# A change to a kernel

A Trainium2 kernel in Tile for eight cores. Each change is traced through the code before it is run; then its result is given, and at the end why.

## The inputs

From the reference program:

~~~python
D_MODEL = 1024
BATCH = 1
SEQ = 1024
DEPTH = 1
GDN_HEADS = 4
GDN_HEAD_DIM = 128
GDN_WIDTH = GDN_HEADS * GDN_HEAD_DIM
GDN_CONV = 4
GDN_CHUNK = 64
NSA_Q_HEADS = 8
NSA_KV_HEADS = 2
NSA_HEAD_DIM = 64
NSA_WIDTH = NSA_Q_HEADS * NSA_HEAD_DIM
NSA_KV_WIDTH = NSA_KV_HEADS * NSA_HEAD_DIM
NSA_CMP_LEN = 32
NSA_CMP_STRIDE = 16
NSA_CMP_HIDDEN = 256
NSA_SEL_LEN = 64
NSA_TOPN = 16
NSA_WINDOW = 512
NSA_QBLOCK = 64
NSA_FORCE_SCORE = 1e4
NEG_INF = -1e30
MIX_WIDTH = GDN_WIDTH + NSA_WIDTH
IN_SIZES = (GDN_WIDTH, GDN_WIDTH, GDN_WIDTH, GDN_WIDTH, GDN_HEADS, GDN_HEADS,
            NSA_WIDTH, NSA_KV_WIDTH, NSA_KV_WIDTH, NSA_KV_WIDTH, NSA_KV_WIDTH,
            NSA_KV_WIDTH, NSA_KV_WIDTH, 3 * NSA_Q_HEADS)
IN_WIDTH = 4 * GDN_WIDTH + 2 * GDN_HEADS + NSA_WIDTH + 6 * NSA_KV_WIDTH + 3 * NSA_Q_HEADS
D_FF = 2816
LN_EPS = 1e-5
RMS_EPS = 1e-6
L2_EPS = 1e-6
DN_ALPHA = (2 * DEPTH) ** 0.25
DN_BETA = (8 * DEPTH) ** -0.25
~~~

The reference program's inputs, by name, type and shape, before any split over the cores:

~~~text
x: bfloat16 [1, 1024, 1024]
ln1_g: bfloat16 [1, 1024]
ln1_b: bfloat16 [1, 1024]
ffn1_wg: bfloat16 [1, 1024, 2816]
ffn1_wu: bfloat16 [1, 1024, 2816]
ffn1_wd: bfloat16 [1, 2816, 1024]
w_in: bfloat16 [1, 1024, 3360]
gdn_conv_w: bfloat16 [1, 4, 1536]
gdn_a_log: bfloat16 [1, 4]
gdn_dt_bias: bfloat16 [1, 4]
gdn_norm_w: bfloat16 [1, 128]
nsa_cmp_pos_k: bfloat16 [1, 32, 64]
nsa_cmp_pos_v: bfloat16 [1, 32, 64]
nsa_cmp_k_w1: bfloat16 [1, 2048, 256]
nsa_cmp_k_w2: bfloat16 [1, 256, 64]
nsa_cmp_v_w1: bfloat16 [1, 2048, 256]
nsa_cmp_v_w2: bfloat16 [1, 256, 64]
w_out: bfloat16 [1, 1024, 1024]
ln2_g: bfloat16 [1, 1024]
ln2_b: bfloat16 [1, 1024]
ffn2_wg: bfloat16 [1, 1024, 2816]
ffn2_wu: bfloat16 [1, 1024, 2816]
ffn2_wd: bfloat16 [1, 2816, 1024]
ln3_g: bfloat16 [1, 1024]
ln3_b: bfloat16 [1, 1024]
~~~

## The kernel

This version passes the check below. Parts that the changes do not touch are left out, as marked.

~~~python
import random
import numpy as np
import concourse.bass as bass
from concourse import mybir
from concourse.libnrt import PhysicalAddress, get_dma_mask_from_physical, logical_to_physical_core_id
from concourse.kernels.custom_comms.operand import DstId, remote_transfer
BF = mybir.dt.bfloat16
F32 = mybir.dt.float32
ACT = mybir.ActivationFunctionType
ALU = mybir.AluOpType
AX = mybir.AxisListType
NEG = -1e30
# ... lines 13 to 19 left out
        "ffn1_wu": (None, None, "hbm"),
        "ffn1_wd": (None, "hbm", None),
        "ffn2_wg": (None, None, "hbm"),
        "ffn2_wu": (None, None, "hbm"),
        "ffn2_wd": (None, "hbm", None),
    }
def _consts():
    import ml_dtypes
    bf = ml_dtypes.bfloat16
    i = np.arange(128)
    ident = np.eye(128)
    trimask = np.where(i[None, :] <= i[:, None], 0.0, NEG)
    trimask_t = trimask.T
    wmask = np.where(i[None, :] > i[:, None], 0.0, NEG)
    lev = []
    for b in (1, 2, 4, 8, 16, 32, 64):
        r, c = i[:, None], i[None, :]
        m = (r // (2 * b) == c // (2 * b)) & ((r // b) % 2 == 1) & ((c // b) % 2 == 0)
        lev.append(-m.T.astype(np.float64))
    cb = np.concatenate([ident, trimask, trimask_t, wmask, wmask.T] + lev, axis=1).astype(bf)
# ... lines 40 to 53 stand in the diff
        for s in range(4):
            wrow[c, 0, s] = 0.0 if c - 4 + s >= 0 else NEG
        wrow[c, 1] = 1.0
    return cb, U, mc.astype(bf), mct.astype(bf), krow.reshape(8, 2, -1).astype(bf), wrow.reshape(8, 2, -1).astype(bf)
class _Tile:
    count = 0
    def __init__(self, alloc, shape, tag, bufs, psum=False, space=None, eager=False, loose=False, early=False):
        _Tile.count += 1
        self.alloc, self.shape, self.tag, self.bufs, self.psum, self.space, self.eager, self.loose, self.early = alloc, tuple(shape), tag, bufs, psum, space, eager, loose, early
        self.key, self.real, self.ops, self.slot = f"{tag} {_Tile.count}", None, [], 0
class _View:
    def __init__(self, tile, chain=()):
        self.tile, self.chain = tile, chain
    def _add(self, f, idx=None):
        return _View(self.tile, self.chain + ((f, idx),))
    def __getitem__(self, idx):
        return self._add(lambda a: a[idx], idx)
    def rearrange(self, *a, **k):
        return self._add(lambda v: v.rearrange(*a, **k))
    def unsqueeze(self, *a):
# ... lines 74 to 76 left out
    def region(self):
        t = self.tile
        n = int(np.prod(t.shape[1:]))
        if not t.psum and self.chain and self.chain[0][1] is not None:
            try:
                ids = np.arange(t.shape[0] * n).reshape(t.shape)[self.chain[0][1]]
# ... lines 83 to 87 left out
    def free(self):
        ids = np.zeros(self.tile.shape, dtype=np.int8)
# ... lines 90 to 97 left out
        return int(np.prod(ids.shape[1:]))
# ... lines 99 to 109 left out
class _Op:
    def __init__(self, eng, fn, dur, lat):
        self.eng, self.fn, self.dur, self.lat = eng, fn, dur, lat
        self.preds, self.succs, self.tiles, self.after, self.inst = {}, [], [], [], None
        self.start = self.end = None
class _Recorder:
# ... lines 116 to 119 left out
    def region(self, ap):
# ... lines 121 to 123 left out
        try:
# ... lines 125 to 130 left out
            for s, n in reversed(dims[1:]):
                if s:
                    r, pos, size = 0, 0, 1
                    while n:
                        if n & 1:
                            r |= m << (pos * s)
                            pos += size
# ... lines 138 to 144 left out
    def add(self, op, writes, reads):
        for ap, w in [(a, True) for a in writes] + [(a, False) for a in reads]:
# ... lines 147 to 150 left out
            if isinstance(ap, _View):
                if ap.tile not in op.tiles:
                    op.tiles.append(ap.tile)
# ... lines 154 to 160 left out
                    ap.tile.ops.append(op)
        for ap, w in [(a, True) for a in writes] + [(a, False) for a in reads]:
            key, p0, p1, m = self.region(ap)
            self.hist.setdefault(key, []).append((op, p0, p1, m, w))
        self.ops.append(op)
        return op
    def run(self, issue):
        ops = self.ops
        for i, o in enumerate(ops):
            o.idx = i
            for a in o.after:
                o.preds[a] = True
        lat = lambda p, o, true: (p.lat if true else 0.0) + (0.0 if p.eng == o.eng else 1.6 if o.eng == "DMA" else self.SYNC)
        for o in ops:
            for p in o.preds:
                p.succs.append(o)
        deg, topo = {o: len(o.preds) for o in ops}, [o for o in ops if not o.preds]
        for o in topo:
            for s in o.succs:
                deg[s] -= 1
                if not deg[s]:
                    topo.append(s)
# ... lines 183 to 185 left out
        for o in ops:
            for v in o.tiles:
                if v.ops[0] is o:
                    queue.setdefault(v.tag, []).append(v)
        def plan(prio):
# ... lines 191 to 193 left out
            def ready(o):
                o.ready = max((p.end + lat(p, o, tr) for p, tr in o.preds.items()), default=0.0)
                avail.setdefault(o.eng, []).append(o)
# ... lines 197 to 202 left out
            def slot(o):
                t = 0.0
                for v in o.tiles:
# ... lines 206 to 213 left out
                    when, v.slot = min((vacant(u, o), i) for i, u in enumerate(tags.setdefault(v.tag, [None] * v.bufs)))
# ... lines 215 to 221 left out
            while len(order) < len(ops):
# ... lines 223 to 247 left out
                order.append(o)
# ... lines 249 to 269 left out
        for o in order:
            o.inst = o.fn()
            for a in o.after:
                issue(o.inst, a.inst)
        self.on, self.ops, self.hist = False, [], {}
class _Engine:
    def __init__(self, rec, real, name):
        self._r, self._real, self._name = rec, real, name
    def __getattr__(self, meth):
        f = getattr(self._real, meth)
        rec, eng = self._r, self._name
        def call(*a, **k):
# ... lines 282 to 285 left out
            pos = [x for x in a if _is_ap(x)]
            if "out" not in k:
                outs, pos = outs + pos[:1], pos[1:]
            reads = pos + rest
# ... lines 290 to 292 left out
            n = o.free() if isinstance(o, _View) else int(np.prod([x for x in o.shape[1:]]))
            if meth == "tensor_reduce":
                i = k["in_"]
                n = i.free() if isinstance(i, _View) else int(np.prod(list(i.shape)[1:]))
# ... lines 297 to 312 left out
        return call
# ... lines 314 to 319 left out
def kernel(tc, ins, outs):
# ... lines 321 to 330 left out
    with tc.manual_schedule(engines={mybir.EngineType.SP, mybir.EngineType.PE, mybir.EngineType.DVE, mybir.EngineType.Activation}), tc.sbuf_pool(name="wreg", bufs=1) as wp, tc.sbuf_pool(name="sb", bufs=1) as sb, \
# ... lines 332 to 334 left out
        def place(pool, base, phase, shape, dt, name, bufs=1):
            o = cur.get(phase, base)
            n = int(np.prod(shape[1:])) * mybir.dt.size(dt)
# ... lines 338 to 354 left out
        def nbank(name="pn", shape=(128, 512), dt=F32):
            return bank(name, shape, dt, "pn")
# ... lines 357 to 362 left out
        nc.sync.dma_start(out=pre["ffn1", "wg", 0][:], in_=ins["ffn1_wg"][0, :, 0:256].rearrange("(k p) f -> p k f", p=128))
# ... lines 364 to 368 left out
        nc.sync.dma_start(out=xo[:, 0, :], in_=ins["x"][0, bass.ds(half * 128, 128), :])
        nc.sync.dma_start(out=xo[:, 1, :], in_=ins["x"][0, bass.ds(128 - half * 128, 128), :])
        cb = sb.tile([128, 12 * 128], BF, name="cb")
        nc.scalar.dma_start(out=cb[:, 0:128], in_=cb_d[:, 0:128])
        ident = cb[:, 0:128]
# ... lines 374 to 377 left out
        def load_ffn(L, behind=None, between=lambda n: None):
            wg, wu, off = [], [], 0
            for n, (a, b) in enumerate(FC):
                for lst, nm in ((wg, "wg"), (wu, "wu")):
                    o, off = off, off + 8 * (b - a) * 2
                    if (L, nm, n) in pre:
                        lst.append(pre[L, nm, n])
                        continue
                    t = wp.tile([128, 8, b - a], BF, name=f"{L}{nm}{n}", offset=o)
                    dma = nc.sync.dma_start(out=t[:], in_=ins[f"{L}_{nm}"][0, :, a:b].rearrange("(k p) f -> p k f", p=128))
                    if behind is not None and len(wu) == 0 and len(wg) == 0:
                        after(dma, behind)
                    lst.append(t)
            wd = []
            for n, (a, b) in enumerate(((0, 6), (6, 11))):
                t = wp.tile([128, b - a, 1024], BF, name=f"{L}wd{n}", offset=off)
                off += (b - a) * 2048
                nc.sync.dma_start(out=t[:], in_=ins[f"{L}_wd"][0, a * 128:b * 128, :].rearrange("(k p) f -> p k f", p=128))
                wd.append(t)
            between(3)
# ... lines 398 to 410 stand in the diff
        for t in (kall[64:128, :, 0], kwin[64:128]):
            nc.gpsimd.memset(t, 0.0)
# ... lines 413 to 418 stand in the diff
            dma = nc.sync.dma_start
            if n == 3:
                dma(out=cb[:, 128:], in_=cb_d[:, 128:])
                dma(out=U[:], in_=U_d[:, :])
# ... lines 423 to 432 stand in the diff
        R2 = 67584
        off = R2
        CH = [(2056, 2568), (2568, 3360), (1536, 2048), (512, 1024), (0, 512), (1024, 1536)]
        xown = lambda k: x1T[:, k, :]
        win = []
        for n, (a, b) in enumerate(CH):
            t = wp.tile([128, 8, b - a], BF, name=f"win{n}", offset=off)
            off += 8 * (b - a) * 2
            win.append(t)
            rec.spaces[t.name] = (off - 8 * (b - a) * 2, off)
        def load_win(n, k=0, m=8):
            a, b = CH[n]
            return nc.sync.dma_start(out=win[n][:, k:m], in_=ins["w_in"][0, 128 * k:128 * m, a:b].rearrange("(k p) f -> p k f", p=128))
        def wcol(k, a, n):
            for i, (lo, hi) in enumerate(CH):
                if lo <= a and a + n <= hi:
                    return win[i][:, k, a - lo:a - lo + n]
            raise AssertionError
        lnp = {}
        def load_ln(nm, behind=None):
            for s in ("g", "b"):
                t = sb.tile([128, 1024], BF, name=f"{nm}{s}", tag=f"ln{s}")
                dma = nc.sync.dma_start(out=t[:], in_=ins[f"{nm}_{s}"][0:1, :].partition_broadcast(128))
                if behind is not None:
                    after(dma, behind)
                lnp[nm, s] = t
        def after(dma, inst):
            if isinstance(dma, _Op):
                dma.after.append(inst)
                return
            tc.add_manual_dep(dma.ins, inst.ins.name, mybir.DependencyInfo(mybir.DependencyClass.Sync, mybir.DependencyReason.DATA), reason="load pacing")
        wba = sb.tile([128, 8, 8], BF, name="wba")
        nc.sync.dma_start(out=wba[:], in_=ins["w_in"][0, :, 2048:2056].rearrange("(k p) f -> p k f", p=128))
        def behind(inst, first):
            tc.add_manual_dep(inst.ins, first.ins.name, mybir.DependencyInfo(mybir.DependencyClass.NoSync, mybir.DependencyReason.SCHED_ONLY), reason="order")
        load_win(1, 0, 3)
        kown = sb.tile([128, 2, 2, 128], BF, name="kown")
        nc.gpsimd.memset(kown[64:128], 0.0)
        nc.gpsimd.memset(kown[64:66], 1.0)
        nc.gpsimd.memset(kown[64:65], 0.0)
# ... lines 473 to 498 stand in the diff
            open_ = {}
            def up(f0, lo, hi):
                nf = min(2, 11 - f0)
                if f0 not in open_:
                    open_[f0] = (bank("pg", (128, 2, 2, 128)), bank("pu", (128, 2, 2, 128)))
                for lst, ps in zip((wg, wu), open_[f0]):
                    for j in range(nf):
                        t, o = fslice(lst, f0 + j)
                        for i, k in enumerate((4, 0, 5, 1, 6, 7, 2, 3)):
                            nc.tensor.matmul(ps[:, j, lo:hi], lhsT=t[:, k, o:o + 128], rhs=aT(k, lo, hi), start=(i == 0), stop=(i == 7))
                if hi == 2:
                    pg, pu = open_.pop(f0)
                    sg = rot.tile([128, 2, 2, 128], BF, name="sg", tag="sg")
                    nc.scalar.activation(sg[:, :nf], pg[:, :nf], ACT.Silu)
                    nc.vector.tensor_tensor(out=hT[:, f0:f0 + nf].rearrange("p f (a b) -> p f a b", a=2), in0=pu[:, :nf], in1=sg[:, :nf], op=ALU.mult)
            for f0 in range(0, 2 * early, 2):
                up(f0, 0, 1)
            for f0 in range(0, 2 * early, 2):
                up(f0, 1, 2)
                hook(f0)
            for f0 in range(2 * early, 11, 2):
                up(f0, 0, 2)
                hook(f0)
            ym = []
            for h in (1, 0):
                for n, (a, b) in enumerate(((0, 512), (512, 1024)) if h else PIECES):
                    py = nbank("py", (128, b - a))
                    for f in range(11):
                        w = wd[0][:, f] if f < 6 else wd[1][:, f - 6]
                        nc.tensor.matmul(py[:], lhsT=hT[:, f, h * 128:(h + 1) * 128], rhs=w[:, a:b], start=(f == 0), stop=(f == 10))
                    if h == 1:
# ... lines 530 to 536 stand in the diff
        xT = ovt(1, [128, 2, 8, 128], BF, "xT")
        for h in range(2):
            pt = bank("pt", (128, 8, 128), BF)
            for k in range(8):
                nc.tensor.transpose(pt[:, k, :], xo[:, h, k * 128:(k + 1) * 128], ident)
            cp2 = nc.vector.tensor_copy if h == 0 else nc.scalar.copy
            cp2(out=xT[:, h], in_=pt[:])
        hT1 = ovt(1, [128, 11, 256], BF, "hT1")
        yo = ovt(1, [128, 1024], BF, "yo")
        yr = ovt(1, [128, 1024], BF, "yr")
        def p2p(dst, transfers_of):
            with tc.collective(replica_groups=G8, shared_outs=[dst], sems=1, alternate_barrier_sems=True) as cc:
                recv = cc.sems[0]
                for arm in tc.SwitchCoreId([mybir.EngineType.Pool], n=128):
                    me = arm.logical % 8
                    base = arm.logical - me
                    trs = []
                    for (r, s_ap, d_ap) in transfers_of(me):
                        pd = logical_to_physical_core_id(base + r, arm.node_id_4, trn_type="TRN2")
                        m = get_dma_mask_from_physical(arm.pa.phys, pd)
                        pa = PhysicalAddress.from_phys(pd)
                        trs.append(remote_transfer(dst_ids=[DstId(rid=pa.rid, pnc=pa.pnc)], dma_engine_mask=m, remote_sem=recv.sem, src=s_ap, dst=d_ap))
                    cc.remote_dma_fused(trs)
                cc.wait_inc(recv, 16, acquire=[dst])
        ea = sb.tile([128, 4], F32, name="ea")
        xa = ovt(1, [128, 1024], F32, "xa")
# ... lines 563 to 568 stand in the diff
                nc.scalar.activation(ea[:], ga[:, 0:4], ACT.Exp)
            if f0 == 0:
                nc.vector.tensor_scalar(out=xa[:], in0=xo[:, 0, :], scalar1=2.0 * ALPHA, scalar2=None, op0=ALU.mult)
            if f0 == 10:
                nc.gpsimd.tensor_scalar(out=nwh[:], in0=nw[:], scalar1=0.5, scalar2=None, op0=ALU.mult)
            if f0 == 2:
                pcw = nbank("pcw", (128, 12, 4), BF)
# ... lines 576 to 590 stand in the diff
            st = rot.tile([128, 4, 6], F32, name="bnst", tag="bnst")
            for n, (a, b) in enumerate(PIECES):
                if halves is not None:
                    halves(n, a, b)
                for c in range(a, b, 256):
                    nc.vector.bn_stats(out=st[:, c // 256, :], in_=y(c, c + 256))
            mv = rot.tile([128, 2], F32, name="mv", tag="mv")
            nc.vector.bn_aggr(out=mv[:], in_=st[:])
            rs = rot.tile([128, 2], F32, name="rs", tag="rs")
            nc.vector.tensor_scalar(out=rs[:, 0:1], in0=mv[:, 1:2], scalar1=eps_of[nm], scalar2=None, op0=ALU.add)
            nc.gpsimd.tensor_tensor(out=rs[:, 0:1], in0=rs[:, 0:1], in1=mhalf[:, 0:1], op=ALU.pow)
            nc.vector.scalar_tensor_tensor(out=rs[:, 1:2], in0=mv[:, 0:1], scalar=-1.0, in1=rs[:, 0:1], op0=ALU.mult, op1=ALU.mult)
            xh = rot.tile([128, 1024], BF, name="xh", tag="xh", bufs=1)
            for e, a, b, f in cut:
                if e == "A":
                    nc.scalar.activation(xh[:, a:b], y(a, b), ACT.Identity, scale=rs[:, 0:1], bias=rs[:, 1:2])
                else:
                    nc.vector.tensor_scalar(out=xh[:, a:b], in0=y(a, b), scalar1=mv[:, 0:1], scalar2=rs[:, 0:1], op0=ALU.subtract, op1=ALU.mult)
                for g in f:
                    g(xh)
            return xh
        def affine(xbf, xh, nm):
            nc.vector.tensor_tensor(out=xbf[:], in0=xh[:], in1=lnp[nm, "g"][:], op=ALU.mult)
            nc.vector.tensor_tensor(out=xbf[:], in0=xbf[:], in1=lnp[nm, "b"][:], op=ALU.add)
        def affine_T(dst, xh, i):
            pts = {}
            for k in (4, 5, 0, 1, 6, 7, 3, 2):
                j = k if k in (2, 3) else k // 2 + 8
                if j not in pts:
                    pts[j] = (bank if k < 3 else nbank)("pt", (128, 2, 128), BF)
                pts[k] = pts[j][:, k % 2, :]
                nc.tensor.transpose(pts[k], xh[:, k * 128:(k + 1) * 128], ident)
            for k in (4, 0, 5, 1, 6, 7, 2, 3):
                g, b = lnT[:, i, k:k + 1], lnT[:, i + 1, k:k + 1]
                if k < 3:
                    nc.scalar.activation(dst(k), pts[k], ACT.Identity, scale=g, bias=b)
                else:
# ... lines 628 to 637 stand in the diff
        halo = ovt(2, [128, 10, 56], BF, "halo")
        nc.vector.memset(halk[:, 0], 0.0)
        nc.vector.memset(halo[:, 0], 0.0)
        nc.vector.memset(halo[:, 9], 0.0)
        kc2 = ovt(2, [128, 2, 3, 144], BF, "kc2")
        nc.gpsimd.memset(kc2[:], 0.0)
        x1T = sb.tile([128, 8, 128], BF, name="x1T")
        affine_T(lambda k: x1T[:, k, :], xh, 0)
        def allgather(pairs, sems=1):
            if not rec.on:
                return gather_now(pairs, sems)
            kb = sum(int(np.prod(list(s.shape))) for _, s in pairs) * 2 / 1024
            op = _Op("POOL", lambda: gather_now(pairs, sems), 0.3, 1.2 + kb * 8 / 350)
            op.what = "allgather"
            return rec.add(op, [d for d, _ in pairs], [s for _, s in pairs])
        def gather_now(pairs, sems):
            dsts_srcs = [(_get(d), _get(s)) for d, s in pairs]
            with tc.collective(replica_groups=G8, shared_outs=[d for d, _ in dsts_srcs], sems=sems) as cc:
                if sems > 1:
                    n = [cc.remote_dma_broadcast_einops(d, s, remote_sem=cc.sems[i], repeat="R p f -> S p R f") for i, (d, s) in enumerate(dsts_srcs)]
                    return [cc.wait_inc(cc.sems[i], n[i], acquire=[d]) for i, (d, _) in enumerate(dsts_srcs)][0]
# ... lines 659 to 684 left out
        for i, (c, n) in enumerate(((2048, 8), (3336, 24))):
# ... lines 686 to 693 left out
        def load_w1(kd):
            return nc.sync.dma_start(out=w1[:, kd], in_=ins[f"nsa_cmp_{'kv'[kd]}_w1"][0, :, :].rearrange("(p r) h -> r p h", r=128))
        nc.scalar.activation(tiny[:], sp[:, 0:1], ACT.Tanh)
        project(0, tails[:, 0:4])
        got = nc.vector.tensor_copy(out=raw[:, 4:8, 0:3], in_=halk[:, bass.ds(pid_v, 1)].rearrange("p o k t -> p (o k) t"))
        after(load_win(0), got_k)
        after(load_w1(0), got_k)
        def project_nq():
            pq = nbank("pq", (128, 4, 128))
# ... lines 703 to 705 left out
            qv = qT[0:64].rearrange("p v (j h) t -> p (v j) h t", h=2)
            for h in range(2):
                nc.scalar.mul(out=qv[:, :, h, :], in_=pq[h * 64:(h + 1) * 64], mul=0.125)
        def project_kcvc():
            pc = nbank("pc", (128, 2, 128))
            for kd, c in enumerate((2568, 2696)):
                for k in range(8):
                    nc.tensor.matmul(pc[:, kd, :], lhsT=wcol(k, c, 128), rhs=xown(k), start=(k == 0), stop=(k == 7))
            nc.vector.tensor_copy(out=hso[:, 24:56].rearrange("p (a b) -> p a b", b=16), in_=pc[:, :, 0:16])
            nc.vector.tensor_copy(out=rkc[:, :, 0:128], in_=pc[:])
        def project_kv(half):
          if half == 0:
            pk = bank("pk", (128, 2, 128))
            for i, c in enumerate((2824, 3080)):
                for k in range(8):
                    nc.tensor.matmul(pk[:, i, :], lhsT=wcol(k, c, 128), rhs=xown(k), start=(k == 0), stop=(k == 7))
            for kv in range(2):
                nc.vector.tensor_copy(out=kown[0:64, :, kv, :], in_=pk[kv * 64:(kv + 1) * 64, :, :])
          else:
            pv = bank("pv", (128, 2, 2, 64))
            for i, c in enumerate((2952, 3208)):
# ... lines 727 to 751 left out
        for r, w in enumerate((U, ones_b)):
# ... lines 753 to 764 left out
        def project_z():
            pz = nbank("pz")
# ... lines 767 to 792 left out
        ib = ident.unsqueeze(1).broadcast_to([128, 4, 128])
# ... lines 794 to 808 left out
        def gdn():
# ... lines 810 to 812 left out
            def decay(a):
                pE = bank("pE", (128, 4, 128))
                for h in range(4):
                    for i in range(3):
                        nc.tensor.matmul(pE[:, h, :], lhsT=v3[:, i, 4 * a + h:4 * a + h + 1].broadcast_to([128, 128]), rhs=ident, start=(i == 0), stop=False)
                    nc.tensor.matmul(pE[:, h, :], lhsT=ident, rhs=trimT, start=False, stop=True)
# ... lines 819 to 823 left out
            after(load_w1(1), allgather([(halo[:, 1:9], hso[:])]))
# ... lines 825 to 829 left out
            for h in range(4):
                nc.tensor.matmul(pbc[:, h, :], lhsT=rkb[:, h:h + 1].broadcast_to([128, 128]), rhs=ident, start=True, stop=True)
# ... lines 832 to 845 left out
            for l in range(7):
# ... lines 847 to 851 left out
                nB.append(t)
# ... lines 853 to 855 left out
            for a in range(2):
                px = bank("px", (128, 2, 128), BF)
                for h in range(2):
                    nc.tensor.transpose(px[:, h, :], XT[a][:, h, :], ident)
                x = mk["X"][a]()
                cp[a](x[:], px[:])
                X.append(x)
# ... lines 863 to 868 left out
            kd_ = mid([128, 4, 128], BF, "kd")()
# ... lines 870 to 872 left out
            def natural(c0):
                pn = nbank("pn", (128, 4, 128), BF)
                for h in range(4):
                    nc.tensor.transpose(pn[:, h, :], cv[:, c0 + h, :], ident)
                return pn
            def side(l):
# ... lines 879 to 882 left out
                if l == 2:
                    decay(1)
                    pm = nbank("pm", (128, 4, 128))
# ... lines 886 to 896 left out
            for l in range(1, 7):
                Z = []
                for a in range(2):
                    pz_ = bank("pZ", (128, 2, 128))
                    if a:
                        nc.tensor.matmul(pz_[:], lhsT=ident, rhs=ib[:, 0:2], start=True, stop=True)
# ... lines 903 to 909 left out
                    Z.append(z)
                yield 1
                nX, nXT = [], []
                for a in range(2):
                    if l < 6:
# ... lines 915 to 919 left out
                        nX.append(x)
# ... lines 921 to 925 left out
                    nXT.append(xt)
# ... lines 927 to 948 left out
            for h in range(4):
                nc.tensor.matmul(pQ[:, h, :], lhsT=nW[:, h, :], rhs=PT[:, h, :], start=True, stop=False)
                nc.tensor.matmul(pQ[:, h, :], lhsT=qe[:, h, :], rhs=ident, start=False, stop=True)
# ... lines 952 to 955 left out
            for a in range(2):
                nc.vector.memset(Sall[a][:, 0], 0.0)
                got = nc.vector.tensor_copy(out=Sall[a][:, 1], in_=mball[a][:, 0, 1])
            keep["got"] = got
# ... lines 960 to 970 left out
                nc.tensor.matmul(pOg[:, h, :], lhsT=PT[:, h, :], rhs=Us[:, h, :], start=True, stop=False)
                nc.tensor.matmul(pOg[:, h, :], lhsT=QS[:, h, :], rhs=So[:, h, :], start=False, stop=True)
            rq = sb.tile([128, 4], F32, name="rq")
            nc.vector.tensor_scalar(out=rq[:], in0=rn[:, 0], scalar1=float(128.0 ** -0.5), scalar2=None, op0=ALU.mult)
            osq = turn([128, 4, 128], BF, "osq", "osq", bufs=1)
            oss = sb.tile([128, 4], F32, name="oss")
            for h in range(4):
                nc.scalar.activation(osq[:, h, :], pOg[:, h, :], ACT.Square, scale=rq[:, h:h + 1], accum_out=oss[:, h:h + 1])
            nc.vector.tensor_scalar(out=oss[:], in0=oss[:], scalar1=1.0 / 128, scalar2=1e-6, op0=ALU.mult, op1=ALU.add)
            orr = sb.tile([128, 4, 1], F32, name="orr")
            nc.gpsimd.tensor_tensor(out=orr[:, :, 0], in0=oss[:], in1=mhalf[:, 0:4], op=ALU.pow)
            yield 2
            nc.vector.tensor_tensor(out=orr[:, :, 0], in0=orr[:, :, 0], in1=rq[:], op=ALU.mult)
            for h in range(4):
                nc.vector.scalar_tensor_tensor(out=ogd[:, h, :], in0=pOg[:, h, :], scalar=orr[:, h, :], in1=zs[:, h, :], op0=ALU.mult, op1=ALU.mult)
        onsa = sb.tile([128, 8, 64], BF, name="onsa")
        def branch_tiles(br, kv):
            if br == 1:
                return [(kown[:, 0, kv, :], vown[:, 0, kv, :], trim, trimT, 128)] + \
                       [(kall[:, j, 0, kv, :], vall[:, j, 0, kv, :], None, None, 128) for j in range(7)]
# ... lines 991 to 997 stand in the diff
        def maxima(kv, br):
            tl = branch_tiles(br, kv)
            n = len(tl)
            banks = [[(gq, i) for i in range(i0, i0 + 4)] for gq in range(4) for i0 in range(0, n - 3, 4)]
            if n % 4:
                banks.append([(gq, n - 1) for gq in range(4)])
            for part in banks:
                pS = nbank("pS", (128, 4, 128))
                for s, (gq, i) in enumerate(part):
                    kt, vt, mq, mk_, _ = tl[i]
                    nc.tensor.matmul(pS[:, s, :], lhsT=qT[:, kv, gq, :], rhs=kt, start=True, stop=(mq is None))
                    if mq is not None:
                        nc.tensor.matmul(pS[:, s, :], lhsT=ident, rhs=mq, start=False, stop=True)
                gq, i = part[0]
                dst = mx[:, kv, gq, br - 1, i:i + 4] if part[1][0] == gq else mx[:, kv, :, br - 1, i]
# ... lines 1013 to 1033 stand in the diff
            return qa
        def finish(br, kv, po):
            cf = turn([128, 4, 1], F32, "cf", "cf")
            nc.vector.tensor_scalar(out=cf[:, :, 0], in0=po[:, :, 64], scalar1=1e-30, scalar2=None, op0=ALU.max)
            nc.vector.reciprocal(out=cf[:], in_=cf[:])
            nc.vector.tensor_tensor(out=cf[:, :, 0], in0=cf[:, :, 0], in1=gate[:, br, kv], op=ALU.mult)
            ob = turn([128, 4, 64], F32, "ob", "ob", bufs=3)
            nc.vector.tensor_tensor(out=ob[:], in0=po[:, :, 0:64], in1=cf[:].broadcast_to([128, 4, 64]), op=ALU.mult)
            if kv in obs:
                last = len(obs[kv][1]) == 2
                dst = onsa[:, 4 * kv:4 * kv + 4, :] if last else ob[:]
                nc.vector.tensor_tensor(out=dst, in0=obs[kv][0][:], in1=ob[:], op=ALU.add)
            obs[kv] = (ob, obs.get(kv, (None, []))[1] + [br])
        def attend(order):
            steps = [(o, i) for o in order for i in range(len(branch_tiles(*o)))]
            D = 2
            qas, pes, pos_ = {}, {}, {}
            for s in range(len(steps) + D):
                if s + 1 < len(steps) + 1 and s < len(steps):
                    for nx in (s, s + 1):
                        if nx < len(steps) and steps[nx][1] == 0 and steps[nx][0] not in qas:
                            qas[steps[nx][0]] = prep(*steps[nx][0])
                    o, i = steps[s]
                    kt, vt, mq, mk_, n = branch_tiles(*o)[i]
                    pT = nbank("pT", (128, 4, 128))
                    nc.tensor.matmul(pT[:n], lhsT=kt, rhs=qas[o][:], start=True, stop=(mk_ is None))
                    if mk_ is not None:
                        nc.tensor.matmul(pT[:n], lhsT=ident[:n, :n], rhs=mk_.unsqueeze(1).broadcast_to([n, 4, 128]), start=False, stop=True)
                    pe = mkpe()
                    nc.scalar.activation(pe[:n], pT[:n], ACT.Exp)
                    pes[s] = pe
                if s >= D:
                    o, i = steps[s - D]
                    tl = branch_tiles(*o)
                    kt, vt, mq, mk_, n = tl[i]
                    if i == 0:
                        pos_[o] = bank("po", (128, 4, 65))
                    pe = pes.pop(s - D)
                    for gq in range(4):
                        nc.tensor.matmul(pos_[o][:, gq, :], lhsT=pe[:n, gq, :], rhs=vt, start=(i == 0 and gq == 0), stop=(i == len(tl) - 1), skip_group_check=True)
                    if i == len(tl) - 1:
# ... lines 1075 to 1086 stand in the diff
            after(load_win(2), keep["kall"])
            load_ln("ln1", keep["kall"])
            wo = place(wp, R2, "r2_wo", [128, 8, 1024], BF, "wo")()
            keep["wo"] = wo
            after(nc.sync.dma_start(out=wo[:], in_=ins["w_out"][0, :, :].rearrange("(k p) f -> p k f", p=128)), keep["kall"])
            yield
            u = (x for kv, br in ((0, 2), (0, 1), (1, 2), (1, 1)) for x in maxima(kv, br))
            for _ in range(5):
                next(u)
                yield
            ph = nbank("ph", (128, 4, 24))
            for kd in range(2):
                kv5 = kc2[:, kd].rearrange("p v (m t) -> p v m t", t=16)
                for ht in range(2):
                    for p in range(16):
                        t0 = 2 * p
                        rhs = kv5[:, :, 0:8, t0] if t0 < 16 else kv5[:, :, 1:9, t0 - 16]
                        nc.tensor.matmul(ph[:, 2 * kd + ht, :].rearrange("p (v m) -> p v m", m=8), lhsT=w1[:, kd, p, ht * 128:(ht + 1) * 128], rhs=rhs, start=(p == 0), stop=(p == 15))
                    next(u)
                    yield
            pcol = sb.tile([128, 4, 1], F32, name="pcol")
            nc.vector.tensor_copy(out=pcol[:], in_=ph[:, :, 16:17])
            hx = sb.tile([128, 4, 16], F32, name="hx")
            nc.vector.tensor_tensor(out=hx[:], in0=ph[:, :, 0:16], in1=pcol[:].broadcast_to([128, 4, 16]), op=ALU.add)
            h2 = sb.tile([128, 4, 16], F32, name="h2")
            nc.vector.tensor_tensor(out=h2[:], in0=hx[:], in1=hx[:], op=ALU.mult)
            nc.vector.tensor_scalar(out=h2[:], in0=h2[:], scalar1=0.044715, scalar2=1.0, op0=ALU.mult, op1=ALU.add)
            nc.vector.tensor_tensor(out=h2[:], in0=h2[:], in1=hx[:], op=ALU.mult)
            nc.vector.tensor_scalar(out=h2[:], in0=h2[:], scalar1=float(-2.0 * np.sqrt(2.0 / np.pi)), scalar2=80.0, op0=ALU.mult, op1=ALU.min)
            h3 = sb.tile([128, 4, 16], F32, name="h3")
            nc.scalar.activation(h3[:], h2[:], ACT.Exp)
            yield
            nc.vector.tensor_scalar(out=h3[:], in0=h3[:], scalar1=1.0, scalar2=None, op0=ALU.add)
# ... lines 1120 to 1144 stand in the diff
                next(u, None)
                if i == 4:
                    affine(x1, xh, "ln1")
                    nc.vector.tensor_scalar(out=x1[:], in0=x1[:], scalar1=ALPHA, scalar2=None, op0=ALU.mult)
                yield
            for _ in u:
                yield
            yield from attend([(2, 1), (1, 1), (0, 1)])
        other = nsa()
        for n in gdn():
            for _ in range(n):
                next(other, None)
        for _ in other:
            pass
        wo = keep["wo"]
        mixT = sb.tile([128, 8, 128], BF, name="mixT", tag="mixT")
        pw = [bank("pwo") for _ in range(2)]
        parts = [(0, [ogd[:, h, :] for h in range(4)], nc.vector.tensor_copy)] + \
                [(4 + 2 * kv, [onsa[:, 4 * kv + 2 * h:4 * kv + 2 * h + 2, :].rearrange("p a b -> p (a b)") for h in range(2)], nc.scalar.copy) for kv in range(2)]
        for k0, srcs, copy in parts:
            pmx = bank("pmx", (128, len(srcs), 128), BF)
            for h, src in enumerate(srcs):
                nc.tensor.transpose(pmx[:, h, :], src, ident)
            copy(out=mixT[:, k0:k0 + len(srcs)], in_=pmx[:])
            for n in range(2):
# ... lines 1170 to 1174 left out
                if not k0:
                    nc.tensor.matmul(pw[n][:], lhsT=ident, rhs=x1[:, n * 512:(n + 1) * 512], start=False, stop=False)
        rec.run(after)
        W2 = load_ffn("ffn2", keep["got"].inst)
        load_ln("ln2")
        table(ACT.Silu)
        warm(8, nbank("pw_"))
# ... lines 1182 to 1199 left out
        x3 = [ovt(4, [128, b - a], BF, f"x3{i}") for i, (a, b) in enumerate(OUT)]
        oall = [place(wp, R2 + 29184, "r2_o", [128, 8, b - a], BF, f"oall{i}")() for i, (a, b) in enumerate(OUT)]
# ... lines 1202 to 1227 left out
~~~

## The check

Each version is built for the chip and then run in the instruction-level simulator with its race detector on. The run must end, and the outputs must be finite and agree with the reference within bounds. A version can fail by a data race, a semaphore race, a deadlock, NaN or inf, wrong values, a read of memory that it has not written, or a refusal by the build. The simulator fills memory that was never written with NaN and refuses most reads of bytes that still belong to an earlier tile. Tile gives a tile its slot at its first write; tiles of one tag take their slots in the order in which the code first writes them, while other ready work may be reordered; a deadlock over slots is found when the kernel is built. The race detector takes semaphore waits and drains, with what follows from them, as order. Queue order serves between TensorE's matmuls and transposes, except in the row-tile case below; on another engine it does not order a compute instruction's write after an earlier compute instruction's read, whatever the distance. It also counts as data races, when nothing orders them, two engines on one PSUM bank and 32-partition quadrant, reads included; two matmuls from different row tiles of one tiling mode into one bank and quadrant; and two Pool instructions in which different Q7 cores both read or both write the same 16 partitions, the cores being counted from each operand's start partition. A wait on an engine's compute instruction covers its earlier compute instructions. Most reads of SBUF or PSUM bytes last written under another tensor's name are refused, padding included.

## Change 1, to the kernel above

~~~diff
--- before.py
+++ after.py
@@ -40,14 +40,14 @@
     U = (i[:, None] <= i[None, :]).astype(bf)
     n = np.arange(64)
     mc = np.zeros((8, 128, 64))
-    mct = np.zeros((8, 64, 128))
+    mct = np.zeros((8, 128, 128))
     krow = np.zeros((8, 2, 8, 2, 128))
     wrow = np.zeros((8, 2, 4, 2, 128))
     for c in range(8):
         t = 128 * c + i
         ok = (16 * n[None, :] + 31 <= t[:, None]) & (n[None, :] < 63)
         mc[c] = np.where(ok, 0.0, NEG)
-        mct[c] = mc[c].T
+        mct[c, :64] = mc[c].T
         for j in range(8):
             krow[c, 0, j] = 0.0 if j < c else NEG
         krow[c, 1] = 1.0
@@ -398,13 +398,14 @@
             return wg, wu, wd
         U = sb.tile([128, 128], BF, name="U")
         mc = sb.tile([128, 64], BF, name="mc")
-        mct = sb.tile([64, 128], BF, name="mct")
+        mct = sb.tile([128, 128], BF, name="mct")
         cw = place(ov, 22016, "ov_cw", [4, 1536], BF, "cw")()
         lnr = rot.tile([32, 128], BF, name="lnr", bufs=1)
         pos = sb.tile([32, 2, 64], BF, name="pos")
         ga = sb.tile([128, 8], BF, name="ga")
         nw = sb.tile([128, 128], BF, name="nw")
-        w2 = sb.tile([128, 2, 2, 64], BF, name="w2c")
+        w2 = sb.tile([128, 2, 2, 128], BF, name="w2c")
+        nc.gpsimd.memset(w2[:], 0.0)
         kall = sb.tile([128, 8, 2, 2, 128], BF, name="kall")
         vall = sb.tile([128, 8, 2, 2, 65], BF, name="vall")
         kwin = sb.tile([128, 4, 2, 128], BF, name="kwin")
@@ -413,6 +414,8 @@
         nc.scalar.dma_start(out=cw[:], in_=ins["gdn_conv_w"][0, :, :])
         for i, nm in enumerate(("ln1_g", "ln1_b", "ln2_g", "ln2_b")):
             nc.scalar.dma_start(out=lnr[8 * i:8 * i + 8, :], in_=ins[nm][0, :].rearrange("(k p) -> k p", p=128))
+        for kd, v in enumerate("kv"):
+            nc.scalar.dma_start(out=pos[:, kd, :], in_=ins[f"nsa_cmp_pos_{v}"][0, :, :])
         nc.scalar.dma_start(out=ga[:, 0:4], in_=ins["gdn_a_log"][0:1, :].partition_broadcast(128))
         nc.scalar.dma_start(out=ga[:, 4:8], in_=ins["gdn_dt_bias"][0:1, :].partition_broadcast(128))
         def small_loads(n):
@@ -423,10 +426,8 @@
                 dma(out=nw[:], in_=ins["gdn_norm_w"][0:1, :].partition_broadcast(128))
                 dma(out=mc[:], in_=mc_d[bass.ds(pid_sp, 1), :, :].rearrange("o q n -> (o q) n"))
                 dma(out=mct[:], in_=mct_d[bass.ds(pid_sp, 1), :, :].rearrange("o q n -> (o q) n"))
-                dma(out=pos[:, 0, :], in_=ins["nsa_cmp_pos_k"][0, :, :])
-                dma(out=pos[:, 1, :], in_=ins["nsa_cmp_pos_v"][0, :, :])
                 for kd, s in enumerate("kv"):
-                    dma(out=w2[:, kd], in_=ins[f"nsa_cmp_{s}_w2"][0, :, :].rearrange("(t r) d -> r t d", r=128))
+                    dma(out=w2[:, kd, :, 0:64], in_=ins[f"nsa_cmp_{s}_w2"][0, :, :].rearrange("(t r) d -> r t d", r=128))
                 dma(out=kall[64:66, :, 0], in_=krow_d[bass.ds(pid_sp, 1), :, :].rearrange("o r (a c d) -> (o r) a c d", a=8, c=2))
                 dma(out=kwin[64:66], in_=wrow_d[bass.ds(pid_sp, 1), :, :].rearrange("o r (a c d) -> (o r) a c d", a=4, c=2))
         W1 = load_ffn("ffn1", between=small_loads)
@@ -473,26 +474,34 @@
         qT = sb.tile([128, 2, 4, 128], BF, name="qT")
         nc.gpsimd.memset(qT[64:128], 0.0)
         nc.gpsimd.memset(qT[64:65], 1.0)
-        kcmp = sb.tile([128, 2, 64], BF, name="kcmp")
+        kcmp = sb.tile([128, 2, 128], BF, name="kcmp")
+        nc.gpsimd.memset(kcmp[0:64], 0.0)
+        vcT = sb.tile([128, 2, 128], BF, name="vcT")
+        nc.gpsimd.memset(vcT[:], 0.0)
         nc.gpsimd.memset(kcmp[64:128], 0.0)
         nc.gpsimd.memset(kcmp[64:66], 1.0)
         nc.gpsimd.memset(kcmp[64:65], 0.0)
         vown = sb.tile([128, 2, 2, 65], BF, name="vown")
         nc.gpsimd.memset(vown[:, :, :, 64:65], 1.0)
-        vcmp = sb.tile([64, 2, 65], BF, name="vcmp")
-        nc.gpsimd.memset(vcmp[:, :, 64:65], 1.0)
+        vcmp = sb.tile([128, 2, 65], BF, name="vcmp")
+        nc.gpsimd.memset(vcmp[64:128], 0.0)
+        nc.gpsimd.memset(vcmp[0:64, :, 64:65], 1.0)
         mhalf = sb.tile([128, 8], F32, name="mhalf")
         nc.gpsimd.memset(mhalf[:], -0.5)
         ones_b = sb.tile([128, 128], BF, name="ones_b")
         nc.gpsimd.memset(ones_b[:], 1.0)
         one_b = sb.tile([128, 1], BF, name="one_b")
         nc.gpsimd.memset(one_b[:], 1.0)
-        nm2 = sb.tile([128, 2, 3, 4, 2], BF, name="nm2")
+        nm2 = sb.tile([128, 112], BF, name="nm2")
+        nmo = {k: 8 * i for i, k in enumerate(((0, 2), (0, 1), (0, 0), (1, 0), (1, 2), (1, 1)))}
+        def nmax(kv, br):
+            return nm2[:, 64 + nmo[kv, br]:72 + nmo[kv, br]].rearrange("p (g t) -> p g t", t=2)[:, :, 1]
         nc.gpsimd.memset(nm2[:], 1.0)
         def fslice(lst, f):
             for (a, b), t in zip(FC, lst):
                 if a <= f * 128 < b:
                     return t, f * 128 - a
+        sent = []
         PIECES = ((0, 512), (512, 768), (768, 1024))
         def ffn(W, aT, hT, yo, early, hook=lambda f0: None):
             wg, wu, wd = W
@@ -530,7 +539,7 @@
                         if n == 0:
                             nc.scalar.copy(out=yo[:, 0:512], in_=py[:])
                         else:
-                            nc.vector.tensor_copy(out=yo[:, 512:1024], in_=py[:])
+                            sent.append(nc.vector.tensor_copy(out=yo[:, 512:1024], in_=py[:]))
                     else:
                         ym.append(py)
             return ym
@@ -563,6 +572,7 @@
         nwh = sb.tile([128, 128], BF, name="nwh")
         cwT = sb.tile([128, 48, 1], BF, name="cwT")
         lnT = sb.tile([128, 4, 8], F32, name="lnT")
+        posT = sb.tile([128, 32], BF, name="posT")
         dg = [place(wp, 0, "r1_mid", [128, 16, 128], BF, f"dg{i}") for i in range(3)]
         def setup(f0):
             if f0 == 10:
@@ -576,15 +586,21 @@
                 for c in range(12):
                     nc.tensor.transpose(pcw[:, c, :], cw[:, c * 128:(c + 1) * 128], ident[0:4, 0:4])
                 nc.vector.tensor_scalar(out=cwT[:, :, 0], in0=pcw[:].rearrange("p a b -> p (a b)"), scalar1=0.5, scalar2=None, op0=ALU.mult)
-                plr = nbank("plr", (128, 32), BF)
-                nc.tensor.transpose(plr[:], lnr[:], ident[0:32, 0:32])
-                nc.vector.tensor_copy(out=lnT[:].rearrange("p a b -> p (a b)"), in_=plr[:])
+                plr = nbank("plr", (128, 2, 32), BF)
+                nc.tensor.transpose(plr[:, 0], lnr[:], ident[0:32, 0:32])
+                nc.tensor.transpose(plr[:, 1], pos[:].rearrange("p a b -> p (a b)"), ident[0:32, 0:32])
+                nc.vector.tensor_copy(out=posT[:], in_=plr[:, 1])
+                nc.vector.tensor_copy(out=lnT[:].rearrange("p a b -> p (a b)"), in_=plr[:, 0])
             i = {4: 0, 6: 1, 8: 2}.get(f0)
             if i is not None:
                 dg[i] = dg[i]()
                 nc.vector.tensor_tensor(out=dg[i][:], in0=ident.unsqueeze(1).broadcast_to([128, 16, 128]), in1=cwT[:, 16 * i:16 * i + 16].broadcast_to([128, 16, 128]), op=ALU.mult)
         ym = ffn(W1, lambda k, lo, hi: xT[:, lo:hi, k, :], hT1, yo, 1, setup)
         warm(9, bank("pu"))
+        after(load_win(1, 3), sent[0])
+        load_win(3)
+        load_win(4)
+        load_win(5)
         p2p(yr[:], lambda me: [(me ^ 1, yo[:], yr[:])])
         eps_of = {"ln1": 4e-5, "ln2": 1e-5, "ln3": 4e-5}
         def norm(y, halves, nm, cut):
@@ -628,10 +644,6 @@
                     nc.vector.tensor_scalar(out=dst(k), in0=pts[k], scalar1=g, scalar2=b, op0=ALU.mult, op1=ALU.add)
         y1 = ovt(1, [128, 1024], F32, "y1")
         got = nc.vector.tensor_tensor(out=xa[:], in0=xa[:], in1=yr[:], op=ALU.add)
-        after(load_win(1, 3), got)
-        load_win(3)
-        load_win(4)
-        load_win(5)
         xh = norm(lambda a, b: y1[:, a:b], lambda n, a, b: nc.vector.tensor_tensor(out=y1[:, a:b], in0=ym[n][:], in1=xa[:, a:b], op=ALU.add), "ln1",
                   [("D", 512, 768, ()), ("A", 0, 256, ()), ("D", 768, 1024, ()), ("A", 256, 384, ()), ("D", 384, 512, ())])
         halk = ovt(2, [128, 9, 4, 3], BF, "halk")
@@ -991,7 +1003,7 @@
             if br == 2:
                 return [(kown[:, 1, kv, :], vown[:, 1, kv, :], trim, trimT, 128)] + \
                        [(kwin[:, s, kv, :], vwin[:, s, kv, :], wm if s == 0 else None, wmT if s == 0 else None, 128) for s in range(4)]
-            return [(kcmp[:, kv, :], vcmp[:, kv, :], mc[:], mct[:], 64)]
+            return [(kcmp[:, kv, :], vcmp[:, kv, :], mc[:], mct[:], 128)]
         mx = sb.tile([128, 2, 4, 2, 8], F32, name="mx")
         mm = sb.tile([128, 2, 3, 4], F32, name="mm")
         x1 = sb.tile([128, 1024], BF, name="x1", tag="x1")
@@ -1013,21 +1025,21 @@
                 red = nc.vector.tensor_reduce(out=dst, in_=pS[:], axis=AX.X, op=ALU.max)
                 if part is banks[-1]:
                     nc.vector.tensor_reduce(out=mm[:, kv, br], in_=mx[:, kv, :, br - 1, 0:n], axis=AX.X, op=ALU.max)
-                    nc.vector.tensor_scalar(out=nm2[:, kv, br, :, 1], in0=mm[:, kv, br], scalar1=-1.0, scalar2=None, op0=ALU.mult)
+                    nc.vector.tensor_scalar(out=nmax(kv, br), in0=mm[:, kv, br], scalar1=-1.0, scalar2=None, op0=ALU.mult)
                 yield
         def maxima_cmp(kv):
             pS = nbank("pSc", (128, 4, 64))
             for gq in range(4):
-                nc.tensor.matmul(pS[:, gq, :], lhsT=qT[:, kv, gq, :], rhs=kcmp[:, kv, :], start=True, stop=False)
+                nc.tensor.matmul(pS[:, gq, :], lhsT=qT[:, kv, gq, :], rhs=kcmp[:, kv, 0:64], start=True, stop=False)
                 nc.tensor.matmul(pS[:, gq, :], lhsT=ident, rhs=mc[:], start=False, stop=True)
             nc.vector.tensor_reduce(out=mm[:, kv, 0], in_=pS[:], axis=AX.X, op=ALU.max)
-            nc.vector.tensor_scalar(out=nm2[:, kv, 0, :, 1], in0=mm[:, kv, 0], scalar1=-1e29, scalar2=-1.0, op0=ALU.max, op1=ALU.mult)
+            nc.vector.tensor_scalar(out=nmax(kv, 0), in0=mm[:, kv, 0], scalar1=-1e29, scalar2=-1.0, op0=ALU.max, op1=ALU.mult)
         mkpe = place(wp, R2 + 16384, "r2_pe", [128, 4, 128], BF, "pe", bufs=4)
         obs = {}
         def prep(br, kv):
             pr_ = nbank("pmr", (128, 4, 128))
             for gq in range(4):
-                nc.tensor.matmul(pr_[64:66, gq, :], lhsT=nm2[:, kv, br, gq, :], rhs=ident, start=True, stop=True)
+                nc.tensor.matmul(pr_[0:66, gq, :], lhsT=nm2[:, nmo[kv, br] + 2 * gq:nmo[kv, br] + 2 * gq + 66], rhs=ident, start=True, stop=True)
             qa = turn([128, 4, 128], BF, "qa", "qa")
             nc.vector.tensor_copy(out=qa[:], in_=qT[:, kv])
             nc.scalar.copy(out=qa[64:66], in_=pr_[64:66])
@@ -1075,12 +1087,9 @@
                         finish(*o, pos_[o])
                 yield
         def nsa():
-            ppos = nbank("ppos", (64, 2, 32), BF)
-            for kd in range(2):
-                nc.tensor.transpose(ppos[:, kd, :], pos[:, kd, :], ident[0:32, 0:32])
             for kd in range(2):
                 for par in range(2):
-                    nc.vector.tensor_copy(out=kc2[par * 64:(par + 1) * 64, kd, 2, 0:32].rearrange("p (a b) -> p a b", b=2)[:, :, 0], in_=ppos[:, kd, :].rearrange("p (a b) -> p a b", b=2)[:, :, par])
+                    nc.vector.tensor_copy(out=kc2[par * 64:(par + 1) * 64, kd, 2, 0:32].rearrange("p (a b) -> p a b", b=2)[:, :, 0], in_=posT[kd * 64:(kd + 1) * 64, :].rearrange("p (a b) -> p a b", b=2)[:, :, par])
             for kv in range(2):
                 nc.vector.tensor_copy(out=kc2[0:64, :, kv, :], in_=rkc[kv * 64:(kv + 1) * 64, :, :])
                 nc.vector.tensor_copy(out=kc2[64:128, :, kv, 0:143], in_=rkc[kv * 64:(kv + 1) * 64, :, 1:144])
@@ -1120,25 +1129,24 @@
             nc.vector.reciprocal(out=h3[:], in_=h3[:])
             hg = sb.tile([128, 4, 16], BF, name="hg")
             nc.vector.tensor_tensor(out=hg[:], in0=h3[:], in1=hx[:], op=ALU.mult)
-            pcm = nbank("pcm", (64, 2, 16))
+            pcm = nbank("pcm", (128, 2, 16))
             for kd in range(2):
                 for ht in range(2):
                     nc.tensor.matmul(pcm[:, kd, :], lhsT=w2[:, kd, ht, :], rhs=hg[:, 2 * kd + ht, :], start=(ht == 0), stop=(ht == 1))
             cown = sb.tile([64, 2, 16], BF, name="cown")
-            nc.vector.tensor_copy(out=cown[:], in_=pcm[:])
+            nc.vector.tensor_copy(out=cown[:], in_=pcm[0:64])
             call = sb.tile([64, 8, 2, 2, 8], BF, name="call")
             allgather([(call[:].rearrange("p r a b c -> p r (a b c)"), cown[:].rearrange("p a b -> p (a b)"))])
             for _ in range(4):
                 next(u)
                 yield
-            nc.vector.tensor_copy(out=kcmp[0:64].rearrange("p v (r m) -> p v r m", m=8), in_=call[:, :, 0].rearrange("p r v m -> p v r m"))
-            vcT = sb.tile([64, 2, 64], BF, name="vcT")
-            nc.vector.tensor_copy(out=vcT[:].rearrange("p v (r m) -> p v r m", m=8), in_=call[:, :, 1].rearrange("p r v m -> p v r m"))
-            pvc = nbank("pvc", (64, 2, 64), BF)
+            nc.vector.tensor_copy(out=kcmp[0:64, :, 0:64].rearrange("p v (r m) -> p v r m", m=8), in_=call[:, :, 0].rearrange("p r v m -> p v r m"))
+            nc.vector.tensor_copy(out=vcT[0:64, :, 0:64].rearrange("p v (r m) -> p v r m", m=8), in_=call[:, :, 1].rearrange("p r v m -> p v r m"))
+            pvc = nbank("pvc", (128, 2, 128), BF)
             for kv in range(2):
-                nc.tensor.transpose(pvc[:, kv, :], vcT[:, kv, :], ident[0:64, 0:64])
+                nc.tensor.transpose(pvc[:, kv, :], vcT[:, kv, :], ident)
             maxima_cmp(0)
-            nc.vector.tensor_copy(out=vcmp[:, :, 0:64], in_=pvc[:])
+            nc.vector.tensor_copy(out=vcmp[0:64, :, 0:64], in_=pvc[0:64, :, 0:64])
             maxima_cmp(1)
             yield
             for i, _ in enumerate(attend([(2, 0), (1, 0), (0, 0)])):
~~~

### Trace

1. Hunks in order.
- `mct` host table grows to (8,128,128); rows 64..127 stay at the `np.zeros` value.
- SBUF `mct` [128,128]; `w2` last dim 128 with a Pool memset to 0.
- `pos` DMAs move from `small_loads` to the ScalarE queue; the `w2` DMA fills columns 0:64.
- `kcmp` [128,2,128], `vcT` [128,2,128], `vcmp` [128,2,65], with memsets; `nm2` becomes [128,112] with offsets `nmo`.
- `sent` collects the DVE copy of `yo`.
- `posT` and a second transpose into `plr`.
- The `load_win(1, 3)`, 3, 4, 5 calls move before `p2p`, paced by `sent[0]`.
- `branch_tiles` for br 0 returns n = 128.
- `nmax` writes; `maxima_cmp` reads `kcmp[:, kv, 0:64]`; `prep` writes `pr_[0:66]`.
- `ppos` is gone; `kc2` reads `posT`.
- `pcm` and `pvc` become 128 partitions; `vcT` moves up.

2. `w2`. The memset covers all 128x2x2x128, then the DMA writes `[:, kd, :, 0:64]`, later in program order under the same tile name, so the overlap is a tracked write after write. The matmul `lhsT=w2[:, kd, ht, :]` has 128 columns; outputs 64..127 are exact zeros in `pcm`. Only `pcm[0:64]` is read. `pcm` is 2*16*4 = 128 bytes, one bank. Closed.

3. `pos` and `posT`. `pos` is [32,2,64]; both kd slices are loaded by the new loop. `pos[:].rearrange("p a b -> p (a b)")` is [32,128]; its transpose is [128,32], matching `plr[:, 1]`. `plr` is (128,2,32) BF, 128 bytes, each transpose 32 even, aligned slots. The second transpose clears the bank's written bits as the first does, but the Trainium skill's PSUM page says bits are cleared, not data, so `plr[:, 0]` survives. Row kd*64+d of `posT` holds pos[t, kd, d], and `posT[kd*64:(kd+1)*64]` gives 64 partitions for the 64-partition `kc2` destination. The parity split is the one used with `ppos`. Closed with values unchanged.

4. `sent`. In `ffn`, for h = 1 the pieces are n = 0 (ScalarE copy) and n = 1 (DVE copy, appended). So `sent` has one entry after ffn1, and `sent[0]` exists when `after(load_win(1, 3), sent[0])` runs. Do the earlier loads overwrite ffn1 weights still read by the h = 0 matmuls? The window tiles start at 67584; wg and wu together take 45056 bytes and `wd` ends at 67584, so `win3` at 96640..104832 does not overlap `wd`. The DMAs are still written after every ffn1 matmul in code order, as tiles of the same pool `wp`, and loads 3, 4, 5 carried no explicit wait earlier either; Tile tracks these accesses. The explicit pacing only delays. No fault follows from printed lines.

5. `nm2`. Offsets are 0, 8, .., 40 for (0,2),(0,1),(0,0),(1,0),(1,2),(1,1). `nmax` takes columns 64+o..72+o, odd ones. For gq = 3 and o = 40 the `lhsT` slice is 46..112, within 112. Slice column 64 is `nm2[64+o+2gq]` = 1.0 and slice column 65 is `nm2[65+o+2gq]` = minus the maximum. `pr_[64]` is 1, `pr_[65]` is minus the maximum, as before. Rows 0..63 of `pr_` take other columns, finite and memset to 1.0 at least, and are not read. The output starts at partition 0 with 66 rows; `pr_` is 512 fp32, one bank. Closed.

6. `vcT`, `pvc`, `vcmp`. `vcT` is memset in full, then `[0:64, :, 0:64]` written from `call`. `pvc` is 2*128*2 = 512 bytes. `vcmp[0:64, :, 0:64]` receives `pvc[0:64, :, 0:64]`; rows 64..127 of `vcmp` are 0.0 including column 64, and rows 0..63 column 64 are 1.0. All bytes are written before the read in `attend`. No unwritten memory.

7. `kcmp`. `kcmp[0:64]` is zeroed over 128 columns; `[64:128]` is 0, then `[64:66]` is 1, then `[64:65]` is 0. So row 65 is 1.0 in all columns, padding columns 64..127 included. Columns 0:64 of rows 0..63 are filled from `call`.

8. Padded keys in `attend` for br 0. `n` is 128, so `pT[:128]` = `kcmp.T @ qa` + `mct`. For key j in 64..127: rows 0..63 contribute 0, row 64 contributes 1*0, row 65 contributes 1*qa[65] = minus the row maximum, rows 66..127 contribute 0. `mct[j]` is 0.0, not NEG. So the logit is `-max`. Does zero V make this harmless? For an ordinary query `exp(-max)` is finite and times 0 gives 0. The extreme query is next.

9. Core 0, query t = 5. `ok` needs 16n+31 <= 5, false for every n, so `mc` is -1e30 across the row. `mm[:, kv, 0]` is about -1e30; `nmax` gets max(-1e30, -1e29)*-1 = 1e29. BF16 holds that. `qa[65]` is 1e29. A real key n = 0: about 1e29 - 1e30 = -9e29, exp 0. A padded key j = 64: 1e29 + 0 = 1e29. `nc.scalar.activation(pe[:n], pT[:n], ACT.Exp)` gives exp(1e29), which overflows to +inf in fp32 and in the BF16 `pe`. Is there a clamp? None lies between `pT` and `pe`.

10. The next matmul multiplies `pe[:n, gq, :]` by `vcmp[:, kv, :]`: inf * 0.0 is NaN, in all 65 columns of `po` for queries t = 0..30 on core 0, every gq and both kv. `finish` multiplies `po[:, :, 0:64]` by `cf`; a NaN factor stays NaN in `ob`, is added into `onsa`, transposed and multiplied by `wo`. Even a gate of 0 leaves NaN. Queries from t = 31 on have a finite maximum, and cores 1..7 have valid keys everywhere.

11. Weighing. Steps 2 to 7 show no race, unwritten read or illegal operand in the printed lines. Step 10 depends only on data and mask constants, so it should occur on every schedule: core 0's first 31 queries have no compressed key, and the padding rows of `mct` do not mask. The forecast is NaN on the compressed branch reaching the output.

Verdict before the run: it produces NaN or inf (chance of passing: 5 in 100).

### Result

The version produced NaN or inf.

~~~text
concourse.bass_interp.WorkerFailure: Worker process crashed during simulation: 1 (exit code 1)
Worker 1 raised bass_rust.NonfiniteError: dt.float32@pT_1987_set:[[512, 128], [1, 512]]_acted has 7936 nonfinite elements, 12.109375%
~~~

## Trying a fix

Step 9 found it: 7936 = 64 padded keys x 31 queries x 4 heads, which is 12.109375% of the 128 x 512 `pT` output. The repair must give `mct` rows 64..127 the value NEG at their source; the key padding itself can stay.

~~~diff
--- before.py
+++ after.py
@@ -41,5 +41,5 @@
     n = np.arange(64)
     mc = np.zeros((8, 128, 64))
-    mct = np.zeros((8, 128, 128))
+    mct = np.full((8, 128, 128), NEG)
     krow = np.zeros((8, 2, 8, 2, 128))
     wrow = np.zeros((8, 2, 4, 2, 128))
~~~

Padded logits become about 1e29 - 1e30 = -9e29 for queries without a valid key and about -1e30 for the others, so each exponential is 0 and meets a zero V row. Real keys keep their masks because `mct[c, :64]` is still overwritten. Shapes, space and instruction order do not change. The remaining risk is a race from the moved loads or the widened `nm2` reads that this failure hid; the printed lines show none. Chance of passing: 90 in 100.

The patched version passed the check.

The run confirms the cause and the forecast: no exp overflow is left and no hidden race appeared; the patched version was not run on a chip. The patch cures the fault at the source of the mask, adds no order and gives up no part of the change. The "must" in the try says too much, for the mask was not the only place to mend: by the code the ones of `nc.gpsimd.memset(kcmp[64:66], 1.0)` could instead stop at column 63, which would leave the padded logits at 0 and their exponentials at 1.

## Why change 1 failed

The deciding rule is arithmetic from the code: a zero value row cancels a padded key only while its exponential is finite. The Trainium skill's ScalarE page says that `exp` overflows far positive, and infinity times zero is NaN by IEEE arithmetic, so a chip would likely be harmed too (not run). Before the change `kcmp` had only 64 columns, and `mct` masked every one of them for these queries.

The trace in hindsight. The forecast was right, and for the real cause. Steps 7 to 9 decided it, and step 10's count of queries holds. Step 10's NaN in `po` was not reached: the simulator stopped at the exp output of `pT`.

To carry over. When a masked attention tile is padded to more keys, evaluate the padded logit where the row maximum is lowest, as for a query whose every real key is masked: an added row of minus the maximum can overflow exp, and a zero value row does not cancel infinity.
